# A change to a kernel

A Trainium2 kernel in Tile. Each change is traced through the code before it is run; then its result is given, and at the end why.

## The reference

~~~python
import math
import jax, jax.numpy as jnp
from jax import lax
import numpy as np
D_MODEL = 1024
BATCH = 1
SEQ = 512
DEPTH = 2
N_A_LAYERS = DEPTH // 2
N_B_LAYERS = DEPTH - N_A_LAYERS
CONV_WIDTH = 31
HEAD_DIM = 64
N_HEADS = D_MODEL // HEAD_DIM
N_KV_HEADS = N_HEADS // 4
GROUP = N_HEADS // N_KV_HEADS
WINDOW = 128
BLOCK = 128
N_BUCKETS = 32
MAX_DISTANCE = 128
D_FF = -(-8 * D_MODEL // (3 * 256)) * 256
EPS = 1e-6
NEG_INF = -1e30
kernel_name = "yoco_conformer_swa_sink_hybrid"
def rmsnorm(x, g):
    xf = x.astype(jnp.float32)
    xf = xf * lax.rsqrt(jnp.mean(xf * xf, axis=-1, keepdims=True) + EPS)
    return (xf * g.astype(jnp.float32)).astype(x.dtype)
def layernorm(x, g, b):
    xf = x.astype(jnp.float32)
    mu = jnp.mean(xf, axis=-1, keepdims=True)
    var = jnp.mean(jnp.square(xf - mu), axis=-1, keepdims=True)
    y = (xf - mu) * lax.rsqrt(var + EPS) * g.astype(jnp.float32) + b.astype(jnp.float32)
    return y.astype(x.dtype)
def swiglu_ffn(x, w_up, w_down):
    gate, up = jnp.split(x @ w_up, 2, axis=-1)
    return (jax.nn.silu(gate) * up) @ w_down
def conformer_conv(x, w_pw1, b_pw1, w_dw, b_dw, ln_g, ln_b, w_pw2, b_pw2):
    a = jax.nn.glu(x @ w_pw1 + b_pw1, axis=-1)
    y = lax.conv_general_dilated(
        a, w_dw[:, None, :].astype(a.dtype), window_strides=(1,),
        padding=((CONV_WIDTH - 1, 0),),
        dimension_numbers=('NWC', 'WIO', 'NWC'),
        feature_group_count=D_MODEL) + b_dw
    y = jax.nn.silu(layernorm(y, ln_g, ln_b))
    return y @ w_pw2 + b_pw2
def t5_causal_bucket(dist):
    max_exact = N_BUCKETS // 2
    d = jnp.maximum(dist, 0)
    log_ratio = jnp.log(jnp.maximum(d, 1).astype(jnp.float32) / max_exact) / math.log(MAX_DISTANCE / max_exact)
    large = max_exact + (log_ratio * (N_BUCKETS - max_exact)).astype(jnp.int32)
    large = jnp.minimum(large, N_BUCKETS - 1)
    return jnp.where(d < max_exact, d, large)
def banded_sink_attention(q, k, v, sinks, rel_bias):
    B, S = q.shape[0], q.shape[1]
    nb = S // BLOCK
    qb = q.reshape(B, nb, BLOCK, N_KV_HEADS, GROUP, HEAD_DIM)
    kb = k.reshape(B, nb, BLOCK, N_KV_HEADS, HEAD_DIM)
    vb = v.reshape(B, nb, BLOCK, N_KV_HEADS, HEAD_DIM)
    pad = ((0, 0), (1, 0), (0, 0), (0, 0), (0, 0))
    k_band = jnp.concatenate([jnp.pad(kb, pad)[:, :-1], kb], axis=2)
    v_band = jnp.concatenate([jnp.pad(vb, pad)[:, :-1], vb], axis=2)
    s = jnp.einsum('bnqhgd,bnkhd->bnhgqk', qb, k_band,
                   preferred_element_type=jnp.float32) * (HEAD_DIM ** -0.5)
    qi = jnp.arange(BLOCK, dtype=jnp.int32)
    kj = jnp.arange(2 * BLOCK, dtype=jnp.int32)
    dist = qi[:, None] + BLOCK - kj[None, :]
    in_window = (dist >= 0) & (dist < WINDOW)
    bias = rel_bias.astype(jnp.float32)[t5_causal_bucket(dist)]
    bias = jnp.transpose(bias, (2, 0, 1)).reshape(N_KV_HEADS, GROUP, BLOCK, 2 * BLOCK)
    key_pos = (jnp.arange(nb, dtype=jnp.int32)[:, None] - 1) * BLOCK + kj[None, :]
    mask = in_window[None, :, :] & (key_pos >= 0)[:, None, :]
    s = jnp.where(mask[None, :, None, None], s + bias, NEG_INF)
    sink = sinks.astype(jnp.float32).reshape(N_KV_HEADS, GROUP, 1, 1)
    m = jnp.maximum(jnp.max(s, axis=-1, keepdims=True), sink)
    p = jnp.exp(s - m)
    probs = p / (jnp.sum(p, axis=-1, keepdims=True) + jnp.exp(sink - m))
    o = jnp.einsum('bnhgqk,bnkhd->bnqhgd', probs.astype(v.dtype), v_band)
    return o.reshape(B, S, N_HEADS * HEAD_DIM)
def setup_inputs(seed: int = 0) -> dict:
    key = jax.random.key(seed)
    ks = jax.random.split(key, 24)
    f32 = jnp.float32
    D, HD, KVD = D_MODEL, N_HEADS * HEAD_DIM, N_KV_HEADS * HEAD_DIM
    nrm = lambda k, shape, scale: jax.random.normal(k, shape, f32) * scale
    gain = lambda k, shape: 1.0 + 0.05 * jax.random.normal(k, shape, f32)
    return {
        "x": jax.random.normal(ks[0], (BATCH, SEQ, D), f32),
        "norm_mix": gain(ks[1], (DEPTH, D)),
        "norm_ffn": gain(ks[2], (DEPTH, D)),
        "conv_w_pw1": nrm(ks[3], (N_A_LAYERS, D, 2 * D), D ** -0.5),
        "conv_b_pw1": nrm(ks[4], (N_A_LAYERS, 2 * D), 0.02),
        "conv_w_dw": nrm(ks[5], (N_A_LAYERS, CONV_WIDTH, D), CONV_WIDTH ** -0.5),
        "conv_b_dw": nrm(ks[6], (N_A_LAYERS, D), 0.02),
        "conv_ln_g": gain(ks[7], (N_A_LAYERS, D)),
        "conv_ln_b": nrm(ks[8], (N_A_LAYERS, D), 0.02),
        "conv_w_pw2": nrm(ks[9], (N_A_LAYERS, D, D), D ** -0.5),
        "conv_b_pw2": nrm(ks[10], (N_A_LAYERS, D), 0.02),
        "norm_kv": gain(ks[11], (D,)),
        "w_kv": nrm(ks[12], (D, 2 * KVD), D ** -0.5),
        "w_q": nrm(ks[13], (N_B_LAYERS, D, HD), D ** -0.5),
        "w_o": nrm(ks[14], (N_B_LAYERS, HD, D), HD ** -0.5),
        "sinks": nrm(ks[15], (N_B_LAYERS, N_HEADS), 0.5),
        "rel_bias": nrm(ks[16], (N_BUCKETS, N_HEADS), 0.5),
        "ffn_w_up": nrm(ks[17], (DEPTH, D, 2 * D_FF), D ** -0.5),
        "ffn_w_down": nrm(ks[18], (DEPTH, D_FF, D), D_FF ** -0.5),
        "norm_final": gain(ks[19], (D,)),
    }
def reference(x, norm_mix, norm_ffn, conv_w_pw1, conv_b_pw1, conv_w_dw, conv_b_dw,
              conv_ln_g, conv_ln_b, conv_w_pw2, conv_b_pw2, norm_kv, w_kv, w_q, w_o,
              sinks, rel_bias, ffn_w_up, ffn_w_down, norm_final):
    B, S = x.shape[0], x.shape[1]
    h = x
    k_shared = v_shared = None
    for l in range(DEPTH):
        if l < N_A_LAYERS:
            i = l
            h = h + conformer_conv(rmsnorm(h, norm_mix[l]), conv_w_pw1[i], conv_b_pw1[i],
                                   conv_w_dw[i], conv_b_dw[i], conv_ln_g[i], conv_ln_b[i],
                                   conv_w_pw2[i], conv_b_pw2[i])
        else:
            if l == N_A_LAYERS:
                kv = rmsnorm(h, norm_kv) @ w_kv
                k_flat, v_flat = jnp.split(kv, 2, axis=-1)
                k_shared = k_flat.reshape(B, S, N_KV_HEADS, HEAD_DIM)
                v_shared = v_flat.reshape(B, S, N_KV_HEADS, HEAD_DIM)
            j = l - N_A_LAYERS
            q = (rmsnorm(h, norm_mix[l]) @ w_q[j]).reshape(B, S, N_HEADS, HEAD_DIM)
            attn = banded_sink_attention(q, k_shared, v_shared, sinks[j], rel_bias)
            h = h + attn @ w_o[j]
        h = h + swiglu_ffn(rmsnorm(h, norm_ffn[l]), ffn_w_up[l], ffn_w_down[l])
    return rmsnorm(h, norm_final)
_drawn_inputs = setup_inputs
def setup_inputs(seed=0):
    import zlib
    import numpy as np
    out = dict(_drawn_inputs(seed))
    spreads = {}
    factors = {'conv_b_pw1': 3.659, 'conv_ln_b': 4.162, 'norm_kv': 4.739, 'sinks': 8.0}
    for name, (base, spread) in spreads.items():
        noise = np.random.default_rng([zlib.crc32(name.encode()), seed]).standard_normal(out[name].shape)
        drawn = base * np.exp(spread * noise) if base else spread * noise
        out[name] = __import__('jax').numpy.asarray(drawn.astype(out[name].dtype))
    for name, factor in factors.items():
        out[name] = (out[name] * factor).astype(out[name].dtype)
    return out
~~~

## The kernel

This version passes the check below. Parts that the changes do not touch are left out, as marked.

~~~python
from contextlib import ExitStack, nullcontext
from itertools import chain
import numpy as np
import concourse.bass as bass
import concourse.tile as tile
from concourse import mybir
from concourse.masks import make_identity
from concourse._compat import with_exitstack
F32 = mybir.dt.float32
F32R = mybir.dt.float32r
AF = mybir.ActivationFunctionType
ALU = mybir.AluOpType
PSUM = bass.MemoryType.PSUM
DRAM = bass.MemoryType.DRAM
P = 128
D = 1024
S = 512
FF = 2816
KT = D // P
FT = FF // P
TAPS = 31
PAD = TAPS - 1
NH = 16
HD = 64
NBLK = S // P
BAND = 2 * P
NBUCKET = 32
EPS = 1e-6
NEG = -1e30
N_WARM = 6
HALVES0 = ((0, 5), (5, 11))
LAST = FT // 2 - 1
# ... lines 33 to 35 left out
N_POOL = ((13, 13, 12, 12), (17, 15, 15, 15))
Q_HEADS = [g * 8 + s * 4 + j for g in range(2) for j in range(4) for s in range(2)]
HEAD_COLS = np.concatenate([np.arange(h * HD, (h + 1) * HD) for h in Q_HEADS])
PARAM_COLS = {}
# ... lines 40 to 44 left out
NPARAM = _c
SEVEN = ("A11 B11", "S3 T3", "S1 T1", "S2 T2", "A12 B21", "S4 B22", "A22 T4")
SEVENS = (1, 3, 5, 6, 8, 9)
SEVEN_FIRST = ("A11 B11", "S1 T1", "S3 T3", "S2 T2", "A12 B21", "S4 B22", "A22 T4")
SEVEN_LOW = ("A11 B11", "S1 T1", "S2 T2", "A12 B21", "S3 T3", "S4 B22", "A22 T4")
def by_seven(layer, pair):
    return layer == 1 and pair in SEVENS
def order_of(kind, pair):
    if kind == "low":
        return SEVEN_LOW
    return SEVEN_FIRST if pair == SEVENS[0] else SEVEN
def ups(layer, pair):
    return [("up", layer, pair, half, which) for half in range(2) for which in range(2)]
SUMS = {"S1": ("A21", "A22"), "S2": ("A11", "S1"), "S3": ("A21", "A11"), "S4": ("A12", "S2")}
def blocks_of(kind, pair):
    return [(kind, pair, n.split()[0]) for n in order_of(kind, pair)]
def is_block(c):
    return isinstance(c[2], str) if len(c) == 3 else False
def chunk_plan():
    plan = []
    def pw2():
        for g in range(2):
            for kp in range(KT // 2):
                plan.append(("pw2", kp, g))
    def ffn(layer, lo, hi):
        for pair in range(lo, hi):
            plan.extend(ups(layer, pair))
        for g in range(2):
            for kp in range(lo, hi):
                plan.append(("down", layer, kp, g))
# ... lines 75 to 93 left out
PLAN = chunk_plan()
NATIVE = {i for i in range(PLAN.index(("up", 0, 1, 0, 0)))}
BLOCKS = [c[:2] + (f"A{a}",) for c in PLAN if len(c) == 3 and c[2] == "S1" for a in (11, 12, 21, 22)]
CHUNKS = [("pw1", w * KT + ct) for ct in range(1, KT) for w in range(2)] + [
    c for c in dict.fromkeys(PLAN) if not is_block(c)] + BLOCKS
CHUNK_AT = {c: i for i, c in enumerate(CHUNKS)}
def lay_weights(w):
# ... lines 101 to 103 left out
    for i, c in enumerate(CHUNKS):
# ... lines 105 to 123 left out
        else:
            src = {"pw2": w["conv_w_pw2"][0], "o": o}.get(c[0])
            if src is None:
                src = w["ffn_w_down"][c[1]]
            kp, g = c[-2], c[-1]
# ... lines 129 to 131 left out
def lay_first(w):
    x = w["x"][0].T.reshape(KT, P, S)[:, :, :256]
    w1 = w["conv_w_pw1"][0].reshape(KT, P, 2, KT, P)[:, :, :, 0].reshape(KT, P, 2 * P)
    t = np.concatenate([x, w1], axis=2).reshape(KT // 2, 2, P, 512)
    return np.ascontiguousarray(t.transpose(0, 2, 1, 3)).reshape(KT // 2, P, 1024)
def lay_params(w):
    vecs = {
        "mix0": w["norm_mix"][0], "mix1": w["norm_mix"][1],
        "ffn0": w["norm_ffn"][0], "ffn1": w["norm_ffn"][1],
        "b1": w["conv_b_pw1"][0], "bdw": w["conv_b_dw"][0],
        "lng": w["conv_ln_g"][0], "lnb": w["conv_ln_b"][0],
        "b2": w["conv_b_pw2"][0], "kv": w["norm_kv"], "fin": w["norm_final"],
    }
    return np.concatenate([vecs[n].reshape(-1, P) for n in PARAM_COLS]).T.copy()
def band_onehot():
    dist = np.arange(128)
    half = NBUCKET // 2
    ratio = np.log(np.maximum(dist, 1).astype(np.float32) / half) / np.float32(np.log(128 / half))
    large = np.minimum(half + (ratio * (NBUCKET - half)).astype(np.int32), NBUCKET - 1)
    bucket = np.where(dist < half, dist, large)
    t = np.zeros((NBUCKET + 1, 3 * P), np.float32)
    t[NBUCKET, :] = 1.0
    for j in range(128, 256):
        t[NBUCKET, j] = 0.0
        t[bucket[255 - j], j] = 1.0
    return t
@with_exitstack
def hybrid_trunk(ctx: ExitStack, tc: tile.TileContext, xT, W, prm_in, wdw_in, sinks, relb, onehot, fin, lead, out):
    nc = tc.nc
    cpool = ctx.enter_context(tc.tile_pool(name="const", bufs=1))
    quads = ctx.enter_context(tc.tile_pool(name="quads", bufs=11))
    wpool = ctx.enter_context(tc.tile_pool(name="wts", bufs=4))
    tmp = ctx.enter_context(tc.tile_pool(name="tmp", bufs=5))
    small = ctx.enter_context(tc.tile_pool(name="small", bufs=4))
    ps = ctx.enter_context(tc.tile_pool(name="ps", bufs=8, space=PSUM))
    dpool = ctx.enter_context(tc.tile_pool(name="dram", bufs=1, space=DRAM))
    ctr = [0]
    def uid(s):
        ctr[0] += 1
        return f"{s}{ctr[0]}"
    def bank():
        return ps.tile([P, 512], F32, tag="bank", name=uid("bank"))
    def quad(dt=F32R):
        return quads.tile([P, 4, 512], dt, tag="quad", name=uid("quad"))
    def temp():
        return tmp.tile([P, 512], F32, tag="tmp", name=uid("tmp"))
    def f32(ap):
        return ap.bitcast(F32)
    stream = {"dma": 0, "split": 0, "use": 0}
    raws, splits = {}, {}
    DMA_AHEAD, SUM_AHEAD, SPLIT_AHEAD = 6, 6, 3
    BASE_AHEAD = 9
    stream.update(base=0, sum=0)
    lo_engine = [nc.vector]
    biased = [None]
    sums_pool = [None]
    latest = []
    sums = {}
    def is_sum(c):
        return is_block(c) and c[2][0] == "S"
    def chunk(c, name=None):
        return W[CHUNK_AT[c if name is None else c[:2] + (name,)]]
    def load(u):
        while stream["base"] < min(len(PLAN), u + BASE_AHEAD):
            c = PLAN[stream["base"]]
            if is_sum(c):
                if sums_pool[0] is None:
                    break
                sums[c[2]] = raws[stream["base"]] = t = sums_pool[0].tile([P, 1024], F32, tag="sum", name=uid("sum"), bufs=4)
                nc.sync.dma_start(t, chunk(c, SUMS[c[2]][0]))
            stream["base"] += 1
        while stream["dma"] < min(len(PLAN), u + DMA_AHEAD):
            i = stream["dma"]
            if not is_sum(PLAN[i]):
                raws[i] = r = wpool.tile([P, 1024], F32, tag="raw", name=uid("raw"), bufs=4)
                nc.sync.dma_start(r, chunk(PLAN[i]))
            stream["dma"] += 1
        while stream["sum"] < min(stream["base"], u + SUM_AHEAD):
            c = PLAN[stream["sum"]]
            if is_sum(c):
                add = SUMS[c[2]][1]
                nc.gpsimd.dma_start(raws[stream["sum"]], made[c[:2] + (add,)] if add[0] == "S" else chunk(c, add),
                                    accum_op=ALU.add)
                made[c] = raws[stream["sum"]]
            stream["sum"] += 1
    made = {}
    def split_weights(hi, lo, src):
        on_act = nc.scalar.copy(hi, src).ins
        with tc.issue_after(biased[0]) if biased[0] else nullcontext():
            latest[:] = [on_act, lo_engine[0].tensor_sub(lo, src, f32(hi)).ins]
    def advance():
        u = stream["use"]
        load(u)
        while stream["split"] < min(len(PLAN), u + SPLIT_AHEAD):
            i = stream["split"]
            stream["split"] += 1
            if i in NATIVE:
                splits[i] = (raws.pop(i), None)
                continue
            hi = wpool.tile([P, 1024], F32R, tag="whi", name=uid("whi"))
            lo = wpool.tile([P, 1024], F32R, tag="wlo", name=uid("wlo"))
            splits[i] = (hi, lo)
            split_weights(hi, lo, raws.pop(i))
    def get_seven(kind, pair, n):
        advance()
        u = stream["use"]
        stream["use"] += 1
        assert PLAN[u] == blocks_of(kind, pair)[n]
        return splits.pop(u)
    jobs, background, rate, seen = [], [], [0], [0]
    def job(gen, *points):
        jobs.append([gen, points, 0])
    def due_at(points, g):
        for (g0, n0), (g1, n1) in zip(points, points[1:]):
            if g <= g1:
                return n0 + (n1 - n0) * (g - g0) / (g1 - g0)
        return 1 << 30
    def pace():
        g = seen[0] = seen[0] + 1
        for j in list(jobs):
            while j[2] < due_at(j[1], g):
                j[2] += 1
                if next(j[0], "end") == "end":
                    jobs.remove(j)
                    break
    def tick(n):
        while n > 0 and background:
            if next(background[0], "end") == "end":
                background.pop(0)
            else:
                n -= 1
    def flush():
        for j in jobs:
            for _ in j[0]:
                pass
        jobs.clear()
        tick(1 << 30)
    due = [0.0]
    def get(*key):
# ... lines 271 to 274 left out
        due[0] -= int(due[0])
        i = stream["use"]
        assert PLAN[i] == key, (PLAN[i], key)
        stream["use"] += 1
        hi, lo = splits.pop(i)
        n = {"kv": 4, "up": 4, "q": 4}.get(key[0], 2)
        sh = dict(a=n)
        return tuple(w and w.rearrange("p (a b) -> p a b", **sh) for w in (hi, lo))
    def mm3(out, w, x, start, stop):
        if w[1] is None:
            nc.tensor.matmul(out, w[0], x, start=start, stop=stop)
            return
        nc.tensor.matmul(out, w[0], x[0], start=start, stop=False)
        nc.tensor.matmul(out, w[0], x[1], start=False, stop=False)
        nc.tensor.matmul(out, w[1], x[0], start=False, stop=stop)
    class Act:
        def __init__(self, n, w=512):
            self.per = 2048 // w
            self.q = [tuple(quads.tile([P, self.per, w], F32R, tag="quad", name=uid("quad")) for _ in range(2))
                      for _ in range(-(-n // self.per))]
        def __getitem__(self, i):
            a, b = self.q[i // self.per]
            return a[:, i % self.per, :], b[:, i % self.per, :]
    class Pairs:
        def __init__(self, n, w=512):
            self.per = 1024 // w
            self.q = [quads.tile([P, self.per, 2, w], F32R, tag="quad", name=uid("quad")) for _ in range(-(-n // self.per))]
        def both(self, i):
            return self.q[i // self.per][:, i % self.per]
        def __getitem__(self, i):
            b = self.both(i)
            return b[:, 0, :], b[:, 1, :]
    def mm2(out, w, x, start, stop):
        first, second = (w[0], x, out), (w[1], x[:, 0, :], out[:, 0, :])
        if stop:
            first, second = second, first
        nc.tensor.matmul(first[2], first[0], first[1], start=start, stop=False)
        nc.tensor.matmul(second[2], second[0], second[1], start=False, stop=stop)
    ALL = slice(0, S)
    HALF = (slice(0, 256), slice(256, 512))
    hT = cpool.tile([P, KT, S], F32, tag="h", name="h")
    h = [hT[:, i, :] for i in range(KT)]
    prm = cpool.tile([P, NPARAM], F32, tag="prm", name="prm")
    wdw = cpool.tile([P, KT, TAPS], F32, tag="wdw", name="wdw")
    w1 = [None] + [quads.tile([P, 2, KT, P], F32, tag="quad", name=uid("w1")) for _ in range(1, KT)]
    both = [wpool.tile([P, 1024], F32, tag="raw", name=uid("both"), bufs=4) for _ in range(KT // 2)]
    x_first = [both[k // 2][:, k % 2 * 512:k % 2 * 512 + 256] for k in range(KT)]
    def w1_of(ct, w, k):
        if ct:
            return w1[ct][:, w, k, :]
        c = k % 2 * 512 + 256 + w * P
        return both[k // 2][:, c:c + P]
    def load_x(tok):
        for i in range(0, KT, 2):
            nc.sync.dma_start(hT[:, i:i + 2, tok], xT[i:i + 2, :, tok].rearrange("k p s -> p k s"))
    def load_w1(ct):
        for w in range(2):
            nc.sync.dma_start(w1[ct][:, w].rearrange("p a b -> p (a b)"), W[CHUNK_AT["pw1", w * KT + ct]])
# ... lines 333 to 337 left out
    warm = small.tile([P, 4], F32, tag="warm", name="warm")
# ... lines 339 to 347 left out
    ones_c = cpool.tile([P, 1], F32, tag="ones_c", name="ones_c")
    nc.gpsimd.memset(ones_c, 1.0)
    ones_b = cpool.tile([P, 2], mybir.dt.bfloat16, tag="ones_b", name="ones_b")
    nc.gpsimd.memset(ones_b, 1.0)
    ones_b = ones_b[:, 0:1]
    ones_m = cpool.tile([P, P], F32, tag="ones_m", name="ones_m")
# ... lines 354 to 357 left out
    ident = cpool.tile([P, P], F32, tag="ident", name="ident")
    make_identity(nc, ident)
    mean_m = cpool.tile([P, P], F32, tag="mean_m", name="mean_m")
    nc.gpsimd.memset(mean_m, 1.0 / D)
    mhalf = cpool.tile([P, 4], F32, tag="mhalf", name="mhalf")
    nc.gpsimd.memset(mhalf, -0.5)
    def col(name, i):
        c = PARAM_COLS[name] + i
        return prm[:, c:c + 1]
    class Rms:
        def __init__(self, bc, tok=ALL, eng=nc.gpsimd):
            self.acc = None
            self.bc, self.tok, self.w = bc, tok, tok.stop - tok.start
            self.eng = eng
            self.stage = 0
        def add(self, t):
            sq = temp()[:, 0:self.w]
            nc.scalar.square(sq, t)
            if self.acc is None:
                self.acc = sq
            else:
                self.eng.tensor_add(sq, self.acc, sq)
                self.acc = sq
        def step1(self):
# ... lines 382 to 388 left out
            ms = small.tile([P, 4], F32, tag="ms", name=uid("ms"))
            nc.vector.tensor_scalar(ms[:, 0:n], st[:, 0:n], 1.0 / D, EPS, op0=ALU.mult, op1=ALU.add)
            self.rs = small.tile([P, 4], F32, tag="rs", name=uid("rs"))
# ... lines 392 to 401 left out
        def step2(self):
            self.step1()
            if self.stage == 2:
                return self.bc[:, self.tok]
            self.stage = 2
            nc.scalar.copy(self.bc[:, self.tok], self.spread())
            return self.bc[:, self.tok]
        def spread(self):
            self.step1()
            pb = bank()[:, 0:self.w]
            self.spread_mm = nc.tensor.matmul(pb, ones_m, self.diag, start=True, stop=True).ins
            return pb
    def new_bc():
        return tmp.tile([P, 512], F32, tag="rsbc", name=uid("rsbc"), bufs=2)
    def split_scaled(dst, src, g):
        nc.scalar.mul(dst[0], src, g)
        return nc.vector.scalar_tensor_tensor(dst[1], src, g, f32(dst[0]), op0=ALU.mult, op1=ALU.subtract)
    def split(dst, src, negative=False):
        if negative:
            nc.scalar.mul(dst[0], src, -1.0)
            nc.vector.scalar_tensor_tensor(dst[1], src, -1.0, f32(dst[0]), op0=ALU.mult, op1=ALU.subtract)
            return
        nc.scalar.copy(dst[0], src)
        nc.vector.tensor_sub(dst[1], src, f32(dst[0]))
    def cut(pair, tok):
        return pair[0][:, tok], pair[1][:, tok]
    def accs(w):
        if w == 512:
            return [bank() for _ in range(4)]
        return [b[:, e * w:(e + 1) * w] for b in (bank(), bank()) for e in range(2)]
    def opens(m, w):
        return w == 512 or m % 2 == 0
    def closes(m, w):
        return w == 512 or m % 2 == 1
# ... lines 436 to 456 left out
    def ffn_part(layer, part, xg, tok, rms, on_h=None, twin=False, plain=None):
        lo, hi = HALVES0[part]
        hid = ffn_up(layer, lo, hi, xg, tok, rms, twin, plain)
        w = tok.stop - tok.start
        for g in range(2):
            if twin:
                banks = [bank().rearrange("p (a s) -> p a s", a=2) for _ in range(4)]
                for kp in range(lo, hi):
                    whi, wlo = get("down", layer, kp, g)
                    order = [(k, m) for k in range(2) for m in range(4)]
                    if kp == hi - 1:
                        order = [(k, m) for m in range(4) for k in range(2)]
                    for k, m in order:
                        sl = slice(m * P, (m + 1) * P)
                        mm2(banks[m], (whi[:, k, sl], wlo[:, k, sl]), hid.both(2 * (kp - lo) + k),
                            kp == lo and k == 0, kp == hi - 1 and k == 1)
                rs_bc = rms.step2()
                for m, b in enumerate(banks):
                    t, hm = temp()[:, 0:w], h[g * 4 + m][:, tok]
                    nc.scalar.copy(t, b[:, 1, :])
                    nc.vector.tensor_add(t, b[:, 0, :], t)
                    nc.gpsimd.tensor_mul(t, t, rs_bc)
                    nc.vector.tensor_add(hm, hm, t)
                continue
            if w == 256:
                full = [bank().rearrange("p (a s) -> p a s", a=2) for _ in range(2)]
                banks = [b[:, e, :] for b in full for e in range(2)]
            else:
                banks = accs(w)
            down_group([(("down", layer, kp, g), 2 * (kp - lo)) for kp in range(lo, hi)],
                       lambda kt: hid[kt], banks)
            if w == 256:
                rs_bc = rms.step2().unsqueeze(1).to_broadcast([P, 2, w])
                for e, b in enumerate(full):
                    i = g * 4 + 2 * e
                    nc.vector.tensor_mul(b, b, rs_bc)
                    nc.vector.tensor_add(hT[:, i:i + 2, tok], b, hT[:, i:i + 2, tok])
                    for k in range(2 if on_h is not None else 0):
                        on_h(i + k)
                continue
            for m in range(4):
                t = h[g * 4 + m][:, tok]
                nc.vector.tensor_add(t, banks[m], t)
                if on_h is not None:
                    on_h(g * 4 + m)
    def ffn_up(layer, lo, hi, xg, tok, rms, twin=False, plain=None):
# ... lines 503 to 541 left out
        for pair in range(lo, hi):
# ... lines 543 to 549 left out
            for half in range(2):
                for which in range(2):
# ... lines 552 to 555 left out
                    for k, m in order:
                        sl = slice(m * P, (m + 1) * P)
                        if twin:
                            mm2(banks[which * 2 + m], (whi[:, k, sl], wlo[:, k, sl]), xg.both(half * 4 + k)[:, :, tok],
                                half == 0 and k == 0, half == 1 and k == 3)
                            continue
                        x = plain[:, half * 4 + k, :] if wlo is None else cut(xg[half * 4 + k], tok)
                        mm3(banks[which * 2 + m], (whi[:, k, sl], wlo and wlo[:, k, sl]), x,
                            half == 0 and k == 0 and opens(m, w), half == 1 and k == 3 and closes(m, w))
                    if half == 0 and which == 1:
                        if w == 512 or twin:
                            rms.step1()
                        for p in pending:
                            evac(*p)
                        pending = []
            if w == 256 and pair == lo and not twin:
                rms.step1()
                pending.append((pair, full))
            else:
                evac(pair, full)
        return hid
    class Next:
        def __init__(self, gains, x=None, bc=None, tok=ALL, eng=nc.gpsimd, plain=None):
            self.gains, self.tok, self.eng, self.plain = gains, tok, eng, plain
            self.x, self.rms = x, None
            self.bc = bc
        def on_h(self, i):
            if self.x is None:
                self.x = {self.gains[0]: Act(KT)}
            if self.rms is None:
                self.bc = new_bc() if self.bc is None else self.bc
                self.rms = Rms(self.bc, self.tok, self.eng)
            g = self.gains[0]
            if self.plain is not None:
                nc.scalar.mul(self.plain[:, i, :], h[i][:, self.tok], col(g, i))
            self.last = split_scaled(cut(self.x[g][i], self.tok), h[i][:, self.tok], col(g, i)).ins
            self.rms.add(h[i][:, self.tok])
        def later(self):
            for g in self.gains[1:]:
                self.x[g] = Act(KT)
                for i in range(KT):
                    with tc.issue_after(self.last):
                        split_scaled(self.x[g][i], h[i], col(g, i))
                    yield
    class Rows:
        def __init__(self, gain, pool):
            self.gain, self.pool = gain, pool
            self.rms = Rms(new_bc(), ALL, nc.vector)
            self.x = Act(KT)
            self.block = {f"B{j + 1}{s + 1}": [q[:, :, HALF[s]] for q in self.x.q[j]] for j in range(2) for s in range(2)}
        def on_h(self, i):
            split_scaled(self.x[i], h[i], col(self.gain, i))
            self.rms.add(h[i])
        def sums(self):
            f = [quad(F32) for _ in range(2)]
            for i in range(KT):
                nc.scalar.mul(f[i // 4][:, i % 4, :], h[i], col(self.gain, i))
            b11, b12, b21, b22 = (x[:, :, s] for x in f for s in HALF)
            t1 = self.pool.tile([P, 1024], F32, tag="sum", name=uid("t1"), bufs=4).rearrange("p (k s) -> p k s", k=4)
            for name, t, f, a, b in (("T1", t1, nc.gpsimd.tensor_sub, b11, b12), ("T3", b12, nc.gpsimd.tensor_sub, b22, b12),
                                     ("T2", b11, nc.gpsimd.tensor_add, b12, b11), ("T4", b21, nc.gpsimd.tensor_sub, b11, b21)):
                f(t, a, b)
                yield
                both = quads.tile([P, 2, 4, 256], F32R, tag="quad", name=uid("rows"))
                self.block[name] = [both[:, a] for a in range(2)]
                split(self.block[name], t, name == "T2")
    def new_gates(pool):
        return pool.tile([P, 2, 2, 2, 256], F32, tag="up", name=uid("up"), bufs=3)
    def plain_pair(pair, rows, pool):
        banks = accs(512)
        steps = None
        for half in range(2):
            for which in range(2):
# ... lines 629 to 638 left out
                if pair == 0:
                    steps = steps or rows.sums()
                    for _ in range(1 + half):
                        next(steps, None)
        rs_bc = rows.rms.step2().rearrange("p (s q) -> p s q", s=2)
        c = new_gates(pool)
        for m in range(2):
            t = temp()
# ... lines 647 to 650 left out
        return c
    def seven_pair(pair, rows, pool, between=None):
        c = new_gates(pool)
        c11, c12, c21, c22 = (c[:, m, s] for m in range(2) for s in range(2))
        acc = {}
        for n, name in enumerate(order_of("up", pair)):
            w = [x.rearrange("p (a k c) -> p a k c", a=2, k=4) for x in get_seven("up", pair, n)]
            a, b = name.split()
# ... lines 659 to 664 left out
            if a == "A11":
                nc.scalar.copy(c11, r)
            elif a == "S1":
                nc.scalar.copy(c22, r)
            elif a == "S2":
                nc.vector.tensor_add(c12, r, c11)
                nc.vector.scalar_tensor_tensor(c21, acc["S3"], -1.0, c12, op0=ALU.mult, op1=ALU.subtract)
                nc.gpsimd.tensor_add(c12, c12, c22)
                nc.gpsimd.tensor_sub(c22, c21, c22)
# ... lines 674 to 688 left out
    FORM = {"B11": 0, "T1": 1, "B12": 2, "T2": 3, "B21": 4, "T3": 5, "B22": 6, "T4": 7}
    def forms_of(c, pool, odd):
        f = c.rearrange("p m s w q -> p (m s w) q")
        hi = quads.tile([P, 8, 256], F32R, tag="quad", name=uid("fhi"))
        if odd:
            lo = pool.tile([P, 8, 256], F32R, tag="form", name=uid("flo"), bufs=1)
        else:
            lo = quads.tile([P, 8, 256], F32R, tag="quad", name=uid("flo"))
        for t, a, b in (("T1", "B11", "B12"), ("T3", "B22", "B12"), ("T2", "B22", "T1"), ("T4", "T2", "B21")):
            (nc.gpsimd.tensor_add if t == "T2" else nc.gpsimd.tensor_sub)(f[:, FORM[t]], f[:, FORM[a]], f[:, FORM[b]])
        for part in (slice(0, 2), slice(3, 4), slice(4, 8)):
            split((hi[:, part], lo[:, part]), f[:, part], part.start == FORM["T2"])
        return hi, lo
    CHAINS = {"A11": ("x", 0, 0), "S1": ("z", 1, 1), "S2": ("x", 0, 1), "A12": ("y", 0, 0), "S3": ("x", 1, 1),
              "S4": ("z", 0, 1), "A22": ("x", 1, 0)}
    def rows_of(g, t):
        return hT[:, g * 4:(g + 1) * 4, t * P:(t + 1) * P]
# ... lines 706 to 730 left out
    inv_s = cpool.tile([P, P], F32, tag="inv_s", name="inv_s")
    nc.gpsimd.memset(inv_s, -1.0 / 256)
    W2 = 256
    N_RAW = 2
    N_EARLY = (8, 4, 5, 3)
    raw = [x[:, HALF[1]] for x in xg]
# ... lines 737 to 740 left out
    def norm_x(rms, tok, pb=None):
        pb = rms.spread() if pb is None else pb
        for i in range(KT):
            src = h[i][:, tok] if tok.start else x_first[i]
            nc.vector.scalar_tensor_tensor(xg[i][:, tok], src, col("mix0", i), pb,
                                           op0=ALU.mult, op1=ALU.mult)
        return pb
    with tc.tile_pool(name="conv", bufs=2) as cv:
        a_pad = [cv.tile([P, PAD + S], F32, tag=f"apad{ct}", name=uid("apad"), bufs=1) for ct in range(KT)]
# ... lines 750 to 775 left out
            def gate(self, rs_bc=None):
                ct, pb, tok = self.ct, self.pb, self.tok
                dst = a_pad[ct][:, PAD + tok.start:PAD + tok.stop]
                sig, lin = temp()[:, 0:W2], pb[:, 0:W2]
                if rs_bc is None:
                    self.sig = nc.scalar.activation(sig, pb[:, W2:2 * W2], AF.Sigmoid, bias=col("b1", KT + ct)).ins
                else:
                    nc.vector.tensor_mul(sig, pb[:, W2:2 * W2], rs_bc)
                    nc.scalar.activation(sig, sig, AF.Sigmoid, bias=col("b1", KT + ct))
                    nc.vector.tensor_mul(lin, lin, rs_bc)
                nc.vector.scalar_tensor_tensor(dst, lin, col("b1", ct), sig, op0=ALU.add, op1=ALU.mult)
        class Half:
            def __init__(self, hf, after=()):
                self.hf, self.after, self.last = hf, after, ()
                self.y = quads.tile([P, KT, W2], F32, tag="quad", name=uid("y"))
                self.shift = None
                self.st = None
                self.n_steps = sum(TAPS - n + 1 for n in N_POOL[hf]) + KT + 10
            def taps(self, ct, c):
# ... lines 795 to 797 left out
                def tap(j):
                    return wdw[:, ct, j:j + 1]
                nd = TAPS - n_pool
                acc, pi = None, 0
                for i in range(nd):
                    while pi * nd < n_pool * (i + 1):
                        j = nd + pi
                        pr = cv.tile([P, W2], F32, tag="pr", name=uid("pr"), bufs=8)
# ... lines 806 to 821 left out
            def conv(self):
                for p in range(0, KT, 2):
                    c = bank()
                    pair = [self.taps(p + e, c[:, e * W2:(e + 1) * W2]) for e in range(2)]
                    while pair:
                        with ExitStack() as st:
                            for ins in (*self.after, *latest):
                                st.enter_context(tc.issue_after(ins))
                            pair = [g for g in pair if next(g, "end") != "end"]
                        yield
            def shift_rows(self):
                self.shift = bank()[:, 0:W2]
                for e in range(2):
                    nc.tensor.matmul(self.shift, inv_s, self.y[:, e, :], start=e == 0, stop=e == 1)
            def squares(self, p):
                self.sq = []
                for ct in (2 * p, 2 * p + 1):
                    yt = self.y[:, ct, :]
                    if ct < 4:
                        nc.vector.tensor_add(yt, yt, self.shift)
                    sq = cv.tile([P, W2], F32, tag="sq", name=uid("sq"), bufs=2)
                    nc.scalar.square(sq, yt)
                    self.sq.append(sq)
            def adds(self, p):
                yy = cv.tile([P, W2], F32, tag="yy", name=uid("yy"), bufs=1)
                nc.gpsimd.tensor_add(yy, self.y[:, 2 * p, :], self.y[:, 2 * p + 1, :])
                nc.gpsimd.tensor_add(self.sq[1], self.sq[0], self.sq[1])
                self.added = yy, self.sq[1]
            def sums(self, p):
                if self.st is None:
                    self.st = bank()
# ... lines 853 to 863 left out
            def scales_a(self):
# ... lines 865 to 869 left out
                mv = small.tile([P, 2], F32, tag="mv", name=uid("mv"))
                nc.vector.tensor_scalar(mv, pt[:, 0:2], 1.0 / D, None, op0=ALU.mult)
                m2 = small.tile([P, 2], F32, tag="m2", name=uid("m2"))
                nc.vector.tensor_mul(m2, pt[:, 0:2], mv)
                nc.vector.tensor_sub(pt[:, 4:6], pt[:, 2:4], m2)
                var = small.tile([P, 2], F32, tag="var", name=uid("var"))
                self.varied = nc.vector.tensor_scalar(var, pt[:, 4:6], 1.0 / D, EPS, op0=ALU.mult, op1=ALU.add).ins
                self.mv, self.var = mv, var
            def scales_b(self):
                mv, var = self.mv, self.var
                rr = small.tile([P, 2], F32, tag="rr", name=uid("rr"))
                nc.gpsimd.tensor_tensor(rr, var, mhalf[:, 0:2], op=ALU.pow)
                self.dg = temp()
                for n, c in enumerate((mv, rr)):
                    for e in range(2):
                        b = (2 * n + e) * P
                        self.spreads = nc.scalar.mul(self.dg[:, b:b + P], ident, c[:, e:e + 1]).ins
            def spread(self):
                self.pb = bank()
                return nc.tensor.matmul(self.pb, ones_m, self.dg, start=True, stop=True).ins
            def rows(self, split_z):
# ... lines 891 to 894 left out
                else:
                    zz = quads.tile([P, KT, W2], F32, tag="quad", name=uid("z"))
# ... lines 897 to 929 left out
        def pw2(z, nxt):
            for g in range(2):
                banks = accs(W2)
                down_group([(("pw2", kp, g), 2 * kp) for kp in range(KT // 2)], lambda kt: z[kt], banks)
                for m in range(4):
                    i = g * 4 + m
                    t = h[i][:, nxt.tok]
                    nc.vector.scalar_tensor_tensor(t, banks[m], col("b2", i), t, op0=ALU.add, op1=ALU.add)
                    nxt.on_h(i)
        sk = cpool.tile([P, NH], F32, tag="sk", name="sk")
        lhs = cv.tile([NBUCKET + 1, NH], F32, tag="lhs", name="lhs", bufs=1)
        oh = cv.tile([NBUCKET + 1, 3 * P], F32, tag="oh", name="oh", bufs=1)
        fs = cv.tile([NH, 3 * P], F32, tag="fs", name="fs", bufs=1)
        fd = dpool.tile([P, NH, 3 * P], F32, tag="fd", name="fd")
        def table_in():
            nc.sync.dma_start(sk, sinks.to_broadcast([P, NH]))
            nc.sync.dma_start(lhs[0:NBUCKET, :], relb)
            nc.sync.dma_start(oh, onehot)
            nc.gpsimd.memset(lhs[NBUCKET:NBUCKET + 1, :], NEG)
        def table():
            pf = bank()
            nc.tensor.matmul(pf[0:NH, 0:3 * P], lhs, oh, start=True, stop=True)
            nc.scalar.mul(fs, pf[0:NH, 0:3 * P], -1.0)
            nc.scalar.mul(sk, sk, -1.0)
            nc.sync.dma_start(fd.rearrange("q h k -> h q k"), fs.unsqueeze(1).to_broadcast([NH, P, 3 * P]))
# ... lines 955 to 961 left out
        def spread0():
            pb0.append(rms0.spread())
            return rms0.spread_mm
# ... lines 965 to 979 left out
        for at_, (hf, ct) in enumerate(projs):
# ... lines 981 to 996 left out
            for f in follow.get(at_, ()):
                with tc.issue_after(last_sig) if f is table else nullcontext(), tc.issue_after(proj.last[1 if f == h0.scales_a or at_ < 11 else 0]):
                    f()
            if at_ == 10:
                h1 = Half(1, h0.last)
                second = h1.background()
            if at_ >= 10:
                with ExitStack() as st:
                    for ins in (gated, h0.copied if at_ == 11 else None, h0.varied if at_ == 11 else None, h0.spreads if at_ >= 12 else None):
                        if ins is None:
                            continue
                        st.enter_context(tc.issue_after(ins))
                    for _ in range(N_EARLY[at_ - 10]):
                        next(second)
                        early += 1
            if at_ == 11:
                h0.scales_b()
        for i, _ in enumerate(h0.rows(False)):
            if i < KT - 1:
                next(second)
                early += 1
        with tc.issue_after(h0.silu):
            late.gate()
        h1.after = [h0.silu]
        base = seen[0]
        job(second, (base, 0), (base + 8, 19), (base + 13, 22), (base + 25, 40), (base + 36, h1.n_steps - early))
        x0 = {"ffn0": Pairs(KT)}
        plain = quads.tile([P, KT, W2], F32, tag="quad", name=uid("plain"))
# ... lines 1025 to 1030 left out
    at = attn.enter_context(tc.tile_pool(name="attn", bufs=2))
    bias = {}
    def read_bias(gp, jp):
        bias[gp, jp] = at.tile([P, 4, BAND], F32, tag="bias", name=uid("bias"), bufs=3)
        for g in range(2):
            yield
            h0_ = gp * 8 + g * 4 + 2 * jp
            nc.sync.dma_start(bias[gp, jp][:, 2 * g:2 * g + 2, :],
                              bass.AP(tensor=fd.tensor, offset=fd.offset + 127 + h0_ * 3 * P,
                                      ap=[[NH * 3 * P - 1, P], [3 * P, 2], [1, BAND]]))
    base = seen[0]
    job(chain(*(read_bias(*b) for b in ((0, 0), (0, 1), (1, 0)))), (base, 0), (base + 30, 7))
    n1 = Next(("ffn0",), x0, bc0, HALF[1])
    pw2(h1.z, n1)
    ffn_part(0, 0, x0["ffn0"], HALF[1], n1.rms, twin=True)
    class Both:
        def step1(self):
            pass
        def step2(self):
            return bc0
    nxt = Next(("kv", "mix1"))
    if True:
        ffn_part(0, 1, x0["ffn0"], ALL, Both(), nxt.on_h)
        x, rms = nxt.x, nxt.rms
        background.append(nxt.later())
        rate[0] = 2
        xkv = x["kv"]
        kq = quads.tile([P, 2, 512], F32, tag="quad", name="kq")
        vq = quads.tile([P, 4, 2, 2, HD], F32, tag="quad", name=uid("vq"))
# ... lines 1060 to 1088 left out
        def query(gp, jp, on_step=None):
            qs[gp, jp] = None
            banks = [bank() for _ in range(2)]
            for half in range(2):
# ... lines 1093 to 1096 left out
                for n, (k, m) in enumerate(order):
                    sl = slice(m * P, (m + 1) * P)
                    mm3(banks[m], (whi[:, k, sl], wlo[:, k, sl]), xq[half * 4 + k], half == 0 and k == 0, half == 1 and k == 3)
                    if n % 4 == 3:
                        if half == 1:
                            if m == 0:
                                qs[gp, jp] = quads.tile([P, 2, 512], F32, tag="quad", name=uid("qs"))
                            nc.vector.scalar_tensor_tensor(qs[gp, jp][:, m, :], banks[m], -HD ** -0.5, rs_bc,
                                                           op0=ALU.mult, op1=ALU.mult)
                        if on_step is not None and n == 7:
                            on_step()
        def pair(gp, jp, n0):
# ... lines 1109 to 1116 left out
            for _ in units:
                sc = at.tile([P, 4, 1 + BAND], F32, tag="sc", name=uid("sc"), bufs=4)
                nc.gpsimd.tensor_copy(sc[:, :, 0].rearrange("p (g e) -> p g e", g=2), sinks4)
                scs.append(sc)
                m4s.append(small.tile([P, 4], F32, tag="m4", name=uid("m4")))
# ... lines 1122 to 1139 left out
            for (n, k0, nk), sc, m4 in zip(units, scs, m4s):
                w = nk * P
                sm = small.tile([P, 4], F32, tag="sm", name=uid("sm"))
# ... lines 1143 to 1152 left out
            for (n, k0, nk), sc in zip(units, scs):
                for kb_ in range(nk):
# ... lines 1155 to 1158 left out
                    pr = at.tile([P, 512], F32, tag="prt", name=uid("prt"), bufs=4)
# ... lines 1160 to 1179 left out
            nc.vector.tensor_sub(lo, src, f32(hi))
            yield
        last_mm = [None]
        def pipeline():
            pairs = [pair(gp, jp, n0) for gp in range(2) for jp in range(2) for n0 in (0, 2)]
            for t in range(len(pairs) + 2):
                for d in (0, 2, 1, 0):
                    if 0 <= t - d < len(pairs):
                        next(pairs[t - d])
                yield
        def drain(it):
            for _ in it:
                pass
# ... lines 1193 to 1195 left out
        def step():
            next(pipe, None)
        for gp, jp in ((0, 1), (1, 0), (1, 1)):
            if (gp, jp) == (1, 0):
                drain(read_bias(1, 1))
            query(gp, jp, step)
        for part in range(2):
            for g in range(2):
                def heads_of(kt):
                    return tuple(os_[part, kt // 2][:, 2 * a + kt % 2, :] for a in range(2))
                if part == 0:
                    ws = [get("o", kp, g) for kp in range(2)]
                    banks = {}
                    for m0, kp in ((0, 0), (0, 1), (2, 0), (2, 1)) if g else ((0, 0), (2, 0), (0, 1), (2, 1)):
# ... lines 1210 to 1212 left out
                        for k, m in order:
                            if m not in banks:
                                banks[m] = bank()
                            mm3(banks[m], [w[:, k, m * P:(m + 1) * P] for w in ws[kp]], heads_of(2 * kp + k),
# ... lines 1217 to 1226 left out
                    nc.vector.tensor_add(h[i], banks[m], h[i])
                    nxt.on_h(i)
            if part == 0:
                drain(pipe)
                attn.close()
                seven = ExitStack()
                pool7 = sums_pool[0] = seven.enter_context(tc.tile_pool(name="seven", bufs=2))
                nxt = Rows("ffn1", pool7)
    flips = iter([(t, g) for t in range(NBLK) for g in range(2)])
    def flip():
        t, g = next(flips)
        b = bank()
        for i in range(4):
            nc.tensor.transpose(b[:, i * P:(i + 1) * P], h[g * 4 + i][:, t * P:(t + 1) * P], ident)
        nc.scalar.copy(rows_of(g, t), b.rearrange("p (i c) -> p i c", i=4))
    forms, signed = {}, None
    for kind, pair in STEPS1:
        if kind == "low":
            if signed is None:
                signed = nxt.rms.rs, cpool.tile([P, 4], F32, tag="nrs", name="nrs")
# ... lines 1247 to 1249 left out
        if by_seven(1, pair):
            c = seven_pair(pair, nxt, pool7, flip if pair == SEVENS[0] else None)
        else:
            c = plain_pair(pair, nxt, pool7)
        if pair == SEVENS[0]:
            flip()
        if pair != LAST:
            forms[pair] = forms_of(c, pool7, pair % 2)
            continue
        hid = quads.tile([P, 2, 2, 512], F32R, tag="quad", name=uid("hid"))
        for m in range(2):
            split([hid[:, e, m].rearrange("p (s q) -> p s q", s=2) for e in range(2)], c[:, m, :, 0, :])
        gain = quads.tile([P, 2, D], F32, tag="quad", name=uid("gain"))[:, 0]
        nc.sync.dma_start(gain, fin.to_broadcast([P, D]))
    whole = [get("down", 1, LAST, g) for g in range(2)]
    for b in range(NBLK):
        tok, rs = slice(b * P, (b + 1) * P), nxt.rms.rs[:, b:b + 1]
        room = quads.tile([P, 4, 512], F32, tag="quad", name=uid("room"))
        ss = small.tile([P, 4], F32, tag="ss", name=uid("ss"))
        for g, (whi, wlo) in enumerate(whole):
            acc = bank()
            for k in range(2):
                xh, xl = (hid[:, e, k, tok] for e in range(2))
                for n, (x, w) in enumerate(((xh, whi), (xh, wlo), (xl, whi))):
                    nc.tensor.matmul(acc, x, w[:, k, :], start=k == 0 and n == 0, stop=k == 1 and n == 2)
            v, o = room[:, g], room[:, 2 + g]
            nc.vector.scalar_tensor_tensor(v.rearrange("p (i c) -> p i c", i=4), acc.rearrange("p (i c) -> p i c", i=4), rs,
                                           rows_of(g, b), op0=ALU.mult, op1=ALU.add)
            nc.scalar.activation(temp(), v, AF.Square, accum_out=ss[:, g:g + 1])
            if g == 0:
                nc.vector.tensor_scalar(ss[:, 2:3], ss[:, 0:1], 1.0 / D, EPS, op0=ALU.mult, op1=ALU.add)
            else:
                nc.vector.scalar_tensor_tensor(ss[:, 3:4], ss[:, 1:2], 1.0 / D, ss[:, 2:3], op0=ALU.mult, op1=ALU.add)
                last = small.tile([P, 1], F32, tag="rs1", name=uid("rs1"))
                nc.gpsimd.tensor_tensor(last, ss[:, 3:4], mhalf[:, 0:1], op=ALU.pow)
# ... lines 1285 to 1293 left out
def kernel(**inputs):
# ... lines 1295 to 1310 left out
    args = [nc.dram_tensor(n, a.shape, mybir.dt.from_np(a.dtype), kind="ExternalInput").ap()
            for n, a in arrays.items()]
    args.append(nc.dram_tensor("out_0_dram", (S, D), F32, kind="ExternalOutput").ap())
# ... lines 1314 to 1318 left out
~~~

## The check

Each version is built for the chip and then run in the instruction-level simulator with its race detector on. The run must end, and the outputs must be finite and agree with the reference within bounds. A version can fail by a data race, a semaphore race, a deadlock, NaN or inf, wrong values, a read of memory that it has not written, or a refusal by the build. The simulator fills memory that was never written with NaN and refuses most reads of bytes that still belong to an earlier tile. Tile gives a tile its slot at its first write; tiles of one tag take their slots in the order in which the code first writes them, while other ready work may be reordered; a deadlock over slots is found when the kernel is built. The race detector takes semaphore waits and drains, with what follows from them, as order. Queue order serves between TensorE's matmuls and transposes, except in the row-tile case below; on another engine it does not order a compute instruction's write after an earlier compute instruction's read, whatever the distance. It also counts as data races, when nothing orders them, two engines on one PSUM bank and 32-partition quadrant, reads included; two matmuls from different row tiles of one tiling mode into one bank and quadrant; and two Pool instructions in which different Q7 cores both read or both write the same 16 partitions, the cores being counted from each operand's start partition. A wait on an engine's compute instruction covers its earlier compute instructions. Most reads of SBUF or PSUM bytes last written under another tensor's name are refused, padding included.

## Change 1, to the kernel above

~~~diff
--- before.py
+++ after.py
@@ -179,49 +179,46 @@
         return ap.bitcast(F32)
     stream = {"dma": 0, "split": 0, "use": 0}
     raws, splits = {}, {}
-    DMA_AHEAD, SUM_AHEAD, SPLIT_AHEAD = 6, 6, 3
-    BASE_AHEAD = 9
-    stream.update(base=0, sum=0)
+    DMA_AHEAD, SPLIT_AHEAD = 6, 3
     lo_engine = [nc.vector]
     biased = [None]
-    sums_pool = [None]
     latest = []
-    sums = {}
+    summed, preparing = {}, [iter(())]
     def is_sum(c):
         return is_block(c) and c[2][0] == "S"
     def chunk(c, name=None):
-        return W[CHUNK_AT[c if name is None else c[:2] + (name,)]]
-    def load(u):
-        while stream["base"] < min(len(PLAN), u + BASE_AHEAD):
-            c = PLAN[stream["base"]]
-            if is_sum(c):
-                if sums_pool[0] is None:
-                    break
-                sums[c[2]] = raws[stream["base"]] = t = sums_pool[0].tile([P, 1024], F32, tag="sum", name=uid("sum"), bufs=4)
-                nc.sync.dma_start(t, chunk(c, SUMS[c[2]][0]))
-            stream["base"] += 1
-        while stream["dma"] < min(len(PLAN), u + DMA_AHEAD):
+        if name is not None:
+            c = c[:2] + (name,)
+        return summed[c] if is_sum(c) else W[CHUNK_AT[c]]
+    def load(upto):
+        while stream["dma"] < min(len(PLAN), upto):
             i = stream["dma"]
-            if not is_sum(PLAN[i]):
-                raws[i] = r = wpool.tile([P, 1024], F32, tag="raw", name=uid("raw"), bufs=4)
-                nc.sync.dma_start(r, chunk(PLAN[i]))
+            r = wpool.tile([P, 1024], F32, tag="raw", name=uid("raw"), bufs=4)
+            nc.sync.dma_start(r, chunk(PLAN[i]))
+            raws[i] = r
             stream["dma"] += 1
-        while stream["sum"] < min(stream["base"], u + SUM_AHEAD):
-            c = PLAN[stream["sum"]]
-            if is_sum(c):
-                add = SUMS[c[2]][1]
-                nc.gpsimd.dma_start(raws[stream["sum"]], made[c[:2] + (add,)] if add[0] == "S" else chunk(c, add),
-                                    accum_op=ALU.add)
-                made[c] = raws[stream["sum"]]
-            stream["sum"] += 1
-    made = {}
+    def prepare():
+        units = [c[:2] for c in PLAN if is_block(c) and c[2] == "S1"]
+        adds = [u + (n,) for i, u in enumerate(units + [None]) for n in ("S1", "S4", "S2", "S3")
+                for u in [units[i - 1] if n == "S4" and i else None if n == "S4" else u] if u]
+        todo = []
+        for c in adds + [None] * 3:
+            if c is not None:
+                summed[c] = dpool.tile([P, 1024], F32, tag=uid("sum"), name=uid("sum"))
+                nc.sync.dma_start(summed[c], chunk(c, SUMS[c[2]][0]))
+                todo.append(c)
+            if c is None or len(todo) > 3:
+                a = todo.pop(0)
+                nc.gpsimd.dma_start(summed[a], chunk(a, SUMS[a[2]][1]), accum_op=ALU.add)
+            yield
     def split_weights(hi, lo, src):
         on_act = nc.scalar.copy(hi, src).ins
         with tc.issue_after(biased[0]) if biased[0] else nullcontext():
             latest[:] = [on_act, lo_engine[0].tensor_sub(lo, src, f32(hi)).ins]
     def advance():
         u = stream["use"]
-        load(u)
+        next(preparing[0], None)
+        load(u + DMA_AHEAD)
         while stream["split"] < min(len(PLAN), u + SPLIT_AHEAD):
             i = stream["split"]
             stream["split"] += 1
@@ -611,7 +608,7 @@
             for i in range(KT):
                 nc.scalar.mul(f[i // 4][:, i % 4, :], h[i], col(self.gain, i))
             b11, b12, b21, b22 = (x[:, :, s] for x in f for s in HALF)
-            t1 = self.pool.tile([P, 1024], F32, tag="sum", name=uid("t1"), bufs=4).rearrange("p (k s) -> p k s", k=4)
+            t1 = self.pool.tile([P, 1024], F32, tag="sum", name=uid("t1"), bufs=1).rearrange("p (k s) -> p k s", k=4)
             for name, t, f, a, b in (("T1", t1, nc.gpsimd.tensor_sub, b11, b12), ("T3", b12, nc.gpsimd.tensor_sub, b22, b12),
                                      ("T2", b11, nc.gpsimd.tensor_add, b12, b11), ("T4", b21, nc.gpsimd.tensor_sub, b11, b21)):
                 f(t, a, b)
@@ -1049,6 +1046,7 @@
         def step2(self):
             return bc0
     nxt = Next(("kv", "mix1"))
+    preparing[0] = prepare()
     if True:
         ffn_part(0, 1, x0["ffn0"], ALL, Both(), nxt.on_h)
         x, rms = nxt.x, nxt.rms
@@ -1230,7 +1228,7 @@
                 drain(pipe)
                 attn.close()
                 seven = ExitStack()
-                pool7 = sums_pool[0] = seven.enter_context(tc.tile_pool(name="seven", bufs=2))
+                pool7 = seven.enter_context(tc.tile_pool(name="seven", bufs=2))
                 nxt = Rows("ffn1", pool7)
     flips = iter([(t, g) for t in range(NBLK) for g in range(2)])
     def flip():
~~~

### Trace

1. The diff, hunk by hunk.
- Stream setup: `SUM_AHEAD`, `BASE_AHEAD`, `sums_pool` and `sums` go; `summed` and `preparing` come.
- `chunk` now returns `summed[c]` for an S block, else a slice of `W`.
- `load` sends every entry of PLAN through tag "raw" (4 slots), including S blocks.
- `prepare` builds S blocks in DRAM tiles, one tag each: a base DMA on nc.sync, then an accumulating DMA on nc.gpsimd up to three entries later.
- `advance` steps `preparing[0]` once, then loads up to `u + DMA_AHEAD`.
- `Rows.sums`: tag "sum" drops from bufs=4 to bufs=1.
- `preparing[0] = prepare()` starts before `ffn_part(0, 1, ...)`; `pool7` no longer feeds `sums_pool`.

2. Names. Do any printed uses of the removed `sums_pool`, `made` or `sums` dictionary remain? The old `load` was their user and the assignment at `pool7` is edited. `rows.sums()` and `def sums` are methods and unaffected. `chunk(c, name)` with name "A21" forms `c[:2] + ("A21",)`, which is in `BLOCKS`, hence in `CHUNK_AT`. With name "S1" it looks in `summed`. Closed.

3. Slots of tag "raw". Previously S blocks bypassed it. Now at use u the loads reach u+5 and the splits reach u+2. The DMAs for u+3 to u+5 are three unsplit tiles, within four slots; earlier slots free after the two reads of `split_weights`, which are traced in the same `advance`. A first write that needs a slot waits on splits issued earlier in code order. No cycle closes here.

4. Tag "sum" with bufs=1: the only remaining printed writer is `t1` in `Rows.sums`, called once through `steps = steps or rows.sums()`. One slot for one tile suffices, and the pool shrinks, so SBUF space falls. Closed.

5. Operands of the new DMAs. The base goes DRAM to DRAM, F32 to F32, [P, 1024] each; the accumulate is issued from nc.gpsimd. The Trainium skill's DMA page ties per-element accumulation to SWDGE, that is to GpSimd, so the engine is legal. Its destination names each element once. The same page warns that an accumulate must wait for the earlier DMA on those bytes; these are pool tiles, so Tile's access tracking gives base write, accumulate and later load their waits. No printed line bypasses the tile here.

6. Does the order of accumulation respect the chain? `SUMS` says S1 = A21 + A22, S2 = A11 + S1, S3 = A21 + A11, S4 = A12 + S2. So S2 must accumulate after S1, and S4 after S2. The intended list seems to be S1, then the previous unit's S4, then S2 and S3. The comprehension is
`for i, u in enumerate(units + [None]) for n in ("S1", "S4", "S2", "S3") for u in [units[i - 1] if n == "S4" and i else None if n == "S4" else u] if u`.
The innermost `for u` rebinds the same `u` as the outermost one; a comprehension has one scope. The value therefore carries from one n to the next. Run by hand, units u0, u1, u2, ...:
- i=0: u=u0. n=S1 gives S1(u0). n=S4 with i=0 sets u=None and is skipped. n=S2 evaluates `else u`, now None: skipped. n=S3 likewise.
- i=1: u=u1. S1(u1). n=S4 sets u=units[0]: S4(u0). n=S2 reads the rebound u: S2(u0). n=S3: S3(u0).
- i=2: S1(u2), S4(u1), S2(u1), S3(u1).
- Last, u=None: S1 skipped; S4, S2, S3 of the last unit follow.
Every block appears once, so nothing is missing, but S4 of a unit stands immediately before S2 of that same unit.

7. Does this raise a KeyError, or does it run? Trips of `for c in adds + [None] * 3`, with an accumulate popped once `len(todo) > 3`:
- trip 1: base S1(u0); trip 2: base S1(u1); trip 3: base S4(u0) = A12.
- trip 4: base S2(u0) = A11; four queued, pop S1(u0): += A22.
- trip 5: base S3(u0); pop S1(u1).
- trip 6: base S1(u2); pop S4(u0): source `chunk(a, "S2")` = `summed[u0 + ("S2",)]`, which exists since trip 4. No KeyError, and those bytes are written.
- trip 7: base S4(u1); pop S2(u0): += S1(u0).
A middle unit repeats it: for u1, S4 pops one trip before S2. The last unit, drained by the trailing `None`s, has the same order.
So at trip 6 S2(u0) holds only A11, and S4(u0) becomes A12 + A11 in place of A12 + A11 + A21 + A22.

8. Could waits turn that order round? Tile records dependencies in code order: the trip 6 DMA reads S2(u0), the trip 7 accumulate writes it, a write after a read that Tile orders. The early read is thus made certain rather than racy. Read data is finite and written under that tile's name, so neither NaN nor an unwritten read appears.

9. Are S blocks ready before `load` asks for them? `prepare` starts before `ffn_part(0, 1)`, whose pairs 5 to 10 give 24 up gets and 12 down gets, followed by kv, q and o gets before the first seven. `chunk_plan`, `get` and the low pairs are partly left out, so the exact margin cannot be formed. `SEVENS` has six up units, about 24 entries, plus low units; the first units' entries come within the first nine trips, well before. No fault is shown here.

10. Does the wrong S4 reach the output? `SEVEN` contains "S4 B22" in every seven product, and `SEVEN_LOW` too; `CHAINS` gives S4 the chain `("z", 0, 1)`. The split of the loaded S4 multiplies B22. The absent S1 = A21 + A22 is a full-size sum of weight blocks, not a rounding term, for all six up pairs and for the low units. Hidden values of layer 1's FFN are then wrong in a quarter of their blocks at least, and they pass through the down projection into `h` and the final norm, remaining finite. No printed line corrects it.

11. Weighing. Slots, space, names and operand rules close. The certain fault is the rebound `u`, which puts each S4's accumulate before its S2's on every schedule, with ordering waits that keep it there. A race on the DRAM tiles is possible only if tracking failed, which no line suggests. The forecast is finite outputs that differ from the reference beyond the bounds.

Verdict before the run: it gives wrong values (chance of passing: 4 in 100).

### Result

The version gave wrong values.

~~~text
output 0 (1, 512, 1024): relative error 1.353e-01 (under 2e-2 is asked for); farthest at (0, 363, 386): -1.8379112482070923 for -0.7767062187194824
~~~

## Trying a fix

Step 6 found it: the innermost `for u` rebinds the outer `u`. The relative error 1.353e-01 against 2e-2, finite at (0, 363, 386), fits a partial S4 sum. The repair must give the chosen unit its own name, so S2 of each unit accumulates before its S4.

~~~diff
--- before.py
+++ after.py
@@ -200,6 +200,6 @@
     def prepare():
         units = [c[:2] for c in PLAN if is_block(c) and c[2] == "S1"]
-        adds = [u + (n,) for i, u in enumerate(units + [None]) for n in ("S1", "S4", "S2", "S3")
-                for u in [units[i - 1] if n == "S4" and i else None if n == "S4" else u] if u]
+        adds = [v + (n,) for i, u in enumerate(units + [None]) for n in ("S1", "S4", "S2", "S3")
+                for v in [units[i - 1] if n == "S4" and i else None if n == "S4" else u] if v]
         todo = []
         for c in adds + [None] * 3:
~~~

The list becomes S1, S2, S3 of the first unit, then S1 of the next, S4 of the first, and so on. Each accumulate comes three trips after its base: S1 at trip 4, S2 at 5, S4 at 8, so each source is complete. The count of blocks and DRAM tiles is unchanged. The last S4 is popped by the final None. The remaining risk is a second numeric fault or a data race that the wrong values hid, which no printed line suggests. Chance of passing: 90 in 100.

The patched version passed the check.

The pass confirms that the order of `adds` was the whole fault the check could see; the patched version was not run on a chip. The patch cures the fault: S4 now adds a finished S2. It gives up nothing of the change, since the DRAM sums, the bases sent ahead of their accumulates and the single "raw" stream stay. By the same trips, the order "S1", "S2", "S3", "S4" within each unit would also add finished sources; it was not run.

## Why change 1 failed

Two things decide it: `SUMS` makes S4 depend on a finished S2, and in Python the loops of one comprehension share one scope. In the kernel before the change, `load` accumulated in PLAN order, where S2 precedes S4 in `SEVEN`, `SEVEN_FIRST` and `SEVEN_LOW`. A chip would compute the same wrong sum by this arithmetic (not run).

The trace in hindsight. The forecast was right. Step 6 decided it, and step 7 followed it to trips 6 and 7; both recount correctly. Two side statements do not hold. Step 3's "earlier slots free after the two reads of `split_weights`" does not hold for entries in `NATIVE`, where `splits[i] = (raws.pop(i), None)` passes the raw tile itself to the matmuls. The S blocks lie outside `NATIVE`, so the verdict stands. Step 10's "a quarter of their blocks at least" is unsupported for the whole layer: `by_seven` sends only the six pairs of `SEVENS`, out of eleven, through S4, and the other five go through `plain_pair`; the lines that place the product of S4 for the up pairs are left out.

Step 9 rested on left-out parts of `chunk_plan` and `get`, and step 8's ordering on Tile's tracking. The patched version keeps the same tiles and the same distance from base to accumulate, and it passed, which settles for the simulator the doubts about slots, missing names, unwritten reads, races and the legality of the DRAM accumulates.

To carry over. When a change replaces plan-ordered sums by a generated list in which one sum feeds another, expand the list by hand, watching for a nested comprehension that reuses an outer variable, and check that each source is finished before it is added.
